# A change to a kernel

A Trainium2 kernel in Tile for eight cores. Each change is traced through the code before it is run; then its result is given, and at the end why.

## The inputs

From the reference program:

~~~python
D_MODEL = 2048
BATCH = 1
SEQ = 512
DEPTH = 1
CHUNK = 64
HEAD_DIM = 64
EPS = 1e-5
A_Q_HEADS = 16
A_KV_HEADS = 4
A_GROUP = A_Q_HEADS // A_KV_HEADS
A_WINDOW = 128
A_PREV_CHUNKS = A_WINDOW // CHUNK - 1
A_WIDTH = A_Q_HEADS * HEAD_DIM
A_KV_WIDTH = A_KV_HEADS * HEAD_DIM
B_HEADS = 16
B_PREV_CHUNKS = 8
B_REL_CLIP = 256
B_WIDTH = B_HEADS * HEAD_DIM
IN_WIDTH = A_WIDTH + 2 * A_KV_WIDTH + 3 * B_WIDTH
D_FF = 4 * D_MODEL
NEG_INF = -1e30
kernel_name = "gated_chunk_hybrid_swa_relbias_encoder"
_drawn_inputs = setup_float32
def setup_float32(seed: int = 0) -> dict:
    key = jax.random.key(0)
    ks = jax.random.split(key, 16)
    f32 = jnp.float32
    def w(k, shape, fan_in):
        return jax.random.normal(k, shape, f32) * (fan_in ** -0.5)
    return {
        "x": jax.random.normal(ks[0], (BATCH, SEQ, D_MODEL), f32),
        "norm_mix_g": 1.0 + 0.05 * jax.random.normal(ks[1], (DEPTH, D_MODEL), f32),
        "w_in": w(ks[2], (DEPTH, D_MODEL, IN_WIDTH), D_MODEL),
        "a_sinks": 0.5 * jax.random.normal(ks[3], (DEPTH, A_KV_HEADS, A_GROUP), f32),
        "b_rel_bias": 0.1 * jax.random.normal(ks[4], (DEPTH, B_HEADS, 2 * B_REL_CLIP + 1), f32),
        "w_branch_a": w(ks[5], (DEPTH, A_WIDTH, D_MODEL), A_WIDTH),
        "w_branch_b": w(ks[6], (DEPTH, B_WIDTH, D_MODEL), B_WIDTH),
        "w_gate": w(ks[7], (DEPTH, D_MODEL, 2 * D_MODEL), D_MODEL),
        "w_out": w(ks[8], (DEPTH, D_MODEL, D_MODEL), D_MODEL),
        "norm_mlp_g": 1.0 + 0.05 * jax.random.normal(ks[9], (DEPTH, D_MODEL), f32),
        "w_mlp_in": w(ks[10], (DEPTH, D_MODEL, D_FF), D_MODEL),
        "w_mlp_out": w(ks[11], (DEPTH, D_FF, D_MODEL), D_FF),
        "norm_final_g": 1.0 + 0.05 * jax.random.normal(ks[12], (D_MODEL,), f32),
    }
def setup_float32(seed=0):
    import zlib
    import numpy as np
    out = dict(_drawn_inputs(seed))
    spreads = {}
    factors = {'norm_mix_g': 4.055, 'a_sinks': 52.776, 'b_rel_bias': 8.0, 'norm_mlp_g': 2.921}
    for name, (base, spread) in spreads.items():
        noise = np.random.default_rng([zlib.crc32(name.encode()), seed]).standard_normal(out[name].shape)
        drawn = base * np.exp(spread * noise) if base else spread * noise
        out[name] = __import__('jax').numpy.asarray(drawn.astype(out[name].dtype))
    for name, factor in factors.items():
        out[name] = (out[name] * factor).astype(out[name].dtype)
    return out
def setup_inputs():
    return {k: jnp.asarray(v).astype(jnp.bfloat16) for k, v in setup_float32(0).items()}
~~~

## The kernel

This version passes the check below.

~~~python
import numpy as np
import concourse.bass as bass
import concourse.tile as tile
from concourse import mybir
from concourse.libnrt import PhysicalAddress, get_dma_mask_from_physical, logical_to_physical_core_id
dt = mybir.dt
BF, F32 = dt.bfloat16, dt.float32
AF = mybir.ActivationFunctionType
OP = mybir.AluOpType
AX = mybir.AxisListType
ALL = ("core_a", "core_b", "hbm")
NEG = -1.0e30
EPS = 1e-5
def input_shard_spec():
    return {
        "x": (None, ALL, None),
        "b_rel_bias": (None, ALL, None),
        "w_branch_a": (None, None, ALL),
        "w_branch_b": (None, None, ALL),
        "w_out": (None, None, ALL),
        "norm_mlp_g": (None, ALL),
        "w_mlp_in": (None, None, ALL),
        "w_mlp_out": (None, ALL, None),
    }
def _consts():
    import ml_dtypes
    p = np.arange(128)[:, None]
    q = np.arange(128)[None, :]
    j = np.arange(256)[None, :]
    ident = (p == q).astype(np.float32)
    grp = (p // 8 == q // 8).astype(np.float32)
    dist = np.abs(127 - p - j + 128).astype(np.float32)
    lo = np.where(p >= 64, 64, 128)
    mask = np.where((j >= lo) & (j < lo + 128), 0.0, NEG).astype(np.float32)
    strip = np.zeros((128, 135), np.float32)
    strip[:, 7:135:8] = (p % 16 == np.arange(16)[None, :])
    c = np.concatenate([ident, grp, dist, mask, strip], axis=1)
    slopes = (2.0 ** (-8.0 * np.arange(1, 17) / 16)).astype(np.float32)
    return c.astype(ml_dtypes.bfloat16), -slopes.reshape(1, 16)
def kernel(tc, ins, outs):
    nc = tc.nc
    out = outs[0]
    G = [list(range(8))]
    cnp, snp = _consts()
    c_dram = nc.inline_tensor(cnp, name="kconsts")
    s_dram = nc.inline_tensor(snp, name="kslopes")
    rext_d = nc.dram_tensor("rext_scratch", [2, 640], BF)
    x = ins["x"][0]
    w_in = ins["w_in"][0]
    w_gate = ins["w_gate"][0]
    from contextlib import ExitStack
    with ExitStack() as es:
        wp = es.enter_context(tc.sbuf_pool(name="wp", bufs=1))
        cp = es.enter_context(tc.sbuf_pool(name="cp", bufs=1))
        ap_ = es.enter_context(tc.sbuf_pool(name="actp", bufs=1))
        ps = es.enter_context(tc.psum_pool(name="ps", bufs=1))
        att_stack = ExitStack()
        tp = att_stack.enter_context(tc.sbuf_pool(name="tp", bufs=1))
        early = ExitStack()
        ep = early.enter_context(tc.sbuf_pool(name="ep", bufs=1))
        PE, SP, POOL = mybir.EngineType.PE, mybir.EngineType.SP, mybir.EngineType.Pool
        ACT, DVE = mybir.EngineType.Activation, mybir.EngineType.DVE
        es.enter_context(tc.manual_schedule(engines={PE, SP, POOL, ACT, DVE}))
        def acc(shape, dtype=F32):
            return ps.tile(shape, dtype, name="bank", tag="bank", bufs=7)
        def obank():
            return ps.tile([128, 512], F32, name="obank", tag="obank", bufs=1)
        SYNC = mybir.DependencyInfo(mybir.DependencyClass.Sync, mybir.DependencyReason.DATA)
        paced = []
        def paced_load(dst, src, lag=3):
            d = nc.sync.dma_start(out=dst, in_=src)
            if len(paced) >= lag:
                tc.add_manual_dep(d.ins, paced[-lag].ins.name, SYNC, reason="pace")
            paced.append(d)
        xown = ep.tile([64, 2048], BF, name="xown")
        cst = cp.tile([128, 903], BF, name="cst")
        xsp = xown[:].rearrange("t (s c) -> t s c", s=4)
        xsrc = x.rearrange("t (s c) -> t s c", s=4)
        nc.sync.dma_start(out=xsp[:, :, 0:128], in_=xsrc[:, :, 0:128])
        grow = cp.tile([16, 128], BF, name="grow")
        nc.gpsimd.dma_start(out=grow[0:16], in_=ins["norm_mix_g"].rearrange("o (k p) -> (o k) p", p=128))
        nc.scalar.dma_start(out=xsp[:, :, 128:512], in_=xsrc[:, :, 128:512])
        pid = nc.sync.partition_id()
        pe_pid = nc.tensor.partition_id()
        ident = cst[:, 0:128]
        onesb = ep.tile([128, 128], BF, name="onesb")
        nc.vector.memset(onesb[:], 1.0)
        nc.gpsimd.affine_select(out=ident, in_=onesb[:], compare_op=OP.is_equal, fill=0.0, base=0, pattern=[[-1, 128]], channel_multiplier=1)
        kvo = (pid // 2) * 64
        col = [(0, kvo + 1024, 64), (64, kvo + 1280, 64), (128, pid * 128, 128), (256, pid * 128 + 2560, 128),
               (384, pid * 128 + 1536, 128), (512, pid * 128 + 3584, 128)]
        wv = w_in.rearrange("(s j p) c -> j p s c", s=4, j=4, p=128)
        win = [ep.tile([128, 4, 640], BF, name=f"win{j}") for j in range(4)]
        tab = ep.tile([2, 513], BF, name="tab")
        win_d = [[] for _ in range(4)]
        def load_win(j, after=None, cols=slice(0, 6), ks=slice(0, 4)):
            for (d0, s0, n) in col[cols]:
                d = nc.sync.dma_start(out=win[j][:, ks, d0:d0 + n], in_=wv[j][:, ks, bass.ds(s0, n)])
                if after is not None:
                    tc.add_manual_dep(d.ins, after, SYNC, reason="pace")
                win_d[j].append(d.ins.name)
        wlate = wp.tile([128, 16384], BF, name="wlate")
        wg = wlate[:, 0:8192].rearrange("p (j k b c) -> p j k b c", j=4, k=4, b=2)
        wgv = w_gate.rearrange("(s j p) c -> j p s c", s=4, j=4, p=128)
        def wg_src(j, ab):
            return wgv[j][:, :, bass.ds(pid * 256 + 2048 * ab, 256)]
        nc.sync.dma_start(out=wg[:, 0, :, 0, :], in_=wg_src(0, 0))
        load_win(0, None, slice(0, 1))
        gmb = cp.tile([128, 2], BF, name="gmb")
        with nc.allow_non_contiguous_dma("256 gains"):
            nc.sync.dma_start(out=gmb[:], in_=ins["norm_mlp_g"][0].rearrange("(k p) -> p k", p=128))
        nc.sync.dma_start(out=tab[:], in_=ins["b_rel_bias"][0])
        warm = ep.tile([128, 512], BF, name="warm")
        nc.vector.memset(warm[:], 0.0)
        tiny = cp.tile([128, 1], F32, name="tiny")
        nc.vector.memset(tiny[:], 1.0)
        epst = cp.tile([128, 1], F32, name="epst")
        nc.vector.memset(epst[:], EPS)
        pba = tp.tile([128, 8, 256], BF, name="pba")
        nc.vector.memset(pba[:, :, 0:64], 0.0)
        nc.scalar.activation(tiny[:], tiny[:], AF.Sqrt)
        wps = obank()
        for _ in range(2):
            nc.tensor.matmul(wps[:], lhsT=warm[:, 0:128], rhs=warm[:], start=True, stop=True)
        xr0 = acc([128, 256], BF)
        spst = acc([128, 80])
        sps = spst[:, 0:64]
        nc.tensor.matmul(spst[:, 64:80], lhsT=grow[0:16], rhs=ident[0:16, 0:16], start=True, stop=True)
        gT16 = cp.tile([128, 16], F32, name="gT16")
        nc.vector.tensor_copy(gT16[:], spst[:, 64:80])
        for b in range(4):
            nc.tensor.transpose(xr0[:, 64 * b:64 * b + 64], xown[:, 512 * b:512 * b + 128], ident[0:64, 0:64])
        for _ in range(4):
            nc.tensor.matmul(wps[:], lhsT=warm[:, 0:128], rhs=warm[:], start=True, stop=True)
        xrp = acc([128, 3, 4, 64], BF)
        gT = gT16[:].rearrange("p (s j) -> p j s", j=4)
        x0v = xr0[:, 0:256].rearrange("p (s t) -> p s t", s=4)
        raws = [ep.tile([128, 2, 64], BF, name=f"raw{n}") for n in range(2)]
        raw_d = None
        for n in range(2):
            raw_0, raw_d = raw_d, nc.vector.tensor_tensor(raws[n][:], x0v[:, 2 * n:2 * n + 2], gT[:, 0, 2 * n:2 * n + 2].unsqueeze(2).to_broadcast([128, 2, 64]), op=OP.mult)
        ss2 = cp.tile([64, 3], F32, name="ss2")
        junk = win[3][0:64].rearrange("p k c -> p (k c)")
        jv = junk[:, 0:2048].rearrange("t (s c) -> t s c", s=4)
        c2 = 2048.0 ** -0.5
        nc.scalar.activation(jv[:, :, 0:128], xsp[:, :, 0:128], AF.Square, scale=c2, accum_out=ss2[:, 0:1])
        nc.scalar.activation(jv[:, :, 128:352], xsp[:, :, 128:352], AF.Square, scale=c2, accum_out=ss2[:, 1:2])
        nc.vector.tensor_tensor_reduce(out=jv[:, :, 352:512], in0=xsp[:, :, 352:512], in1=xsp[:, :, 352:512], scale=1.0, scalar=2048 * EPS,
                                       op0=OP.mult, op1=OP.add, accum_out=ss2[:, 2:3])
        rs = cp.tile([64, 1], F32, name="rs")
        nc.scalar.activation(ss2[:, 0:1], ss2[:, 0:1], AF.Identity, bias=ss2[:, 1:2])
        nc.scalar.activation(rs[:], ss2[:, 2:3], AF.Sqrt, scale=1.0 / 2048, bias=ss2[:, 0:1])
        xg = ep.tile([128, 4, 4, 64], F32, name="xg")
        def scale_g(j):
            nc.vector.tensor_tensor(xg[:, j], x0v if j == 0 else xrp[:, j - 1], gT[:, j].unsqueeze(2).to_broadcast([128, 4, 64]), op=OP.mult)
        nc.vector.reciprocal(rs[:], rs[:])
        mk = ep.tile([64, 2, 64], BF, name="mk")
        nc.vector.tensor_scalar_mul(mk[:, 0], ident[0:64, 0:64], rs[:, 0:1])
        nc.vector.scalar_tensor_tensor(out=mk[:, 1], in0=ident[0:64, 0:64], scalar=rs[:, 0:1], in1=mk[:, 0], op0=OP.mult, op1=OP.subtract)
        xraw = ap_.tile([128, 2, 2, 8, 64], BF, name="xraw", tag="ag", bufs=8)
        rr = ap_.tile([128, 8, 128], F32, name="rr", tag="ag", bufs=8)
        rt = ep.tile([128, 64], F32, name="rt")
        rext = ep.tile([2, 640], BF, name="rext")
        eb = tp.tile([128, 2, 512], BF, name="eb")
        xnT = [ap_.tile([128, 4, 8, 64], BF, name=f"xnT{j}", tag="ag", bufs=8) for j in range(1, 4)]
        xn0 = ap_.tile([128, 2, 2, 8, 64], BF, name="xnT0", tag="ag", bufs=8)
        pieces = [(xnT[j][:], j + 1) for j in range(3)]
        xrs = ep.tile([128, 16, 64], BF, name="xrs")
        gate = ap_.tile([128, 2, 2, 512], BF, name="gate")
        with tc.collective(replica_groups=G, shared_outs=[xraw[:, 0], xraw[:, 1], rr[:, :, 0:64]] + [t for t, _ in pieces], sems=6) as cc:
            for n in range(2):
                inc = cc.remote_dma_broadcast_einops(xraw[:, n], raws[n][:], remote_sem=cc.sems[n], repeat="R p k t -> S p k R t")
                cc.wait_inc(cc.sems[n], inc, acquire=[xraw[:, n]])
            d = nc.sync.dma_start(out=wg[:, 0, :, 1, :], in_=wg_src(0, 1))
            tc.add_manual_dep(d.ins, raw_0.ins.name, SYNC, reason="pace")
            load_win(0, raw_d.ins.name, slice(1, 2))
            load_win(0, raw_d.ins.name, slice(2, 3), slice(0, 2))
            gpart = [acc([128, 512]) for _ in range(4)]
            for gi, (g, n) in enumerate(((0, 0), (2, 0), (0, 1), (2, 1), (1, 0), (1, 1), (3, 0), (3, 1))):
                if gi == 1:
                    for j in range(1, 4):
                        for b in range(4):
                            nc.tensor.transpose(xrp[:, j - 1, b, :], xown[:, 512 * b + 128 * j:512 * b + 128 * j + 128], ident[0:64, 0:64])
                    for c in range(2):
                        nc.tensor.matmul(sps, lhsT=onesb[0:64, :], rhs=mk[:, c], start=(c == 0), stop=(c == 1))
                for k in range(2 * n, 2 * n + 2):
                    nc.tensor.matmul(gpart[g][:], lhsT=wg[:, 0, k, g % 2, 128 * (g // 2):128 * (g // 2) + 128],
                                     rhs=xraw[:, k // 2, k % 2], start=(k == 0), stop=(k == 3))
            rt_d = nc.scalar.copy(rt[:], sps)
            load_win(0, rt_d.ins.name, slice(2, 3), slice(2, 4))
            load_win(0, rt_d.ins.name, slice(3, 6))
            for j in range(1, 4):
                scale_g(j)
            gm = cp.tile([128, 2], F32, name="gm")
            nc.vector.tensor_copy(gm[:], gmb[:])
            inc = cc.remote_dma_broadcast_einops(rr[:, :, 0:64], rt[:], remote_sem=cc.sems[2], repeat="R p t -> S p R t")
            cc.wait_inc(cc.sems[2], inc, acquire=[rr[:, :, 0:64]])
            gate_i = rt_d.ins.name
            nc.gpsimd.tensor_tensor(xn0[:, 1, 1], xraw[:, 1, 1], rr[:, :, 0:64], op=OP.mult)
            for n, (dst, j) in enumerate(pieces):
                o = ep.tile([128, 4, 64], BF, name=f"xo{n}")
                d = nc.gpsimd.tensor_tensor(o[:], xg[:, j], rt[:].unsqueeze(1).to_broadcast([128, 4, 64]), op=OP.mult)
                tc.add_manual_dep(d.ins, win_d[j - 1][(3, 1, 1)[n]], SYNC, reason="pace")
                inc = cc.remote_dma_broadcast_einops(dst, o[:], remote_sem=cc.sems[3 + n], repeat="R p k t -> S p k R t")
                cc.wait_inc(cc.sems[3 + n], inc, acquire=[dst])
                if n == 0:
                    for k in range(3):
                        nc.vector.tensor_tensor(xn0[:, k // 2, k % 2], xraw[:, k // 2, k % 2], rr[:, :, 0:64], op=OP.mult)
                    xrsv = xrs[:].rearrange("p (s j) t -> p j s t", j=4)
                    nc.scalar.copy(xrsv[:, 0], x0v)
                    nc.scalar.copy(xrsv[:, 1:4], xrp[:])
                    nc.scalar.activation(tiny[:], tiny[:], AF.Exp)
                    nc.vector.tensor_copy(rext[:, 0:256], tab[:, 512:513].to_broadcast([2, 256]))
                    nc.vector.tensor_copy(rext[:, 256:640], tab[:, 511:127:-1])
                    for g in range(4):
                        nc.vector.tensor_tensor(gate[:, g % 2, g // 2].rearrange("p (r t) -> p r t", r=8),
                                                gpart[g][:].rearrange("p (r t) -> p r t", r=8), rr[:, :, 0:64], op=OP.mult)
                    load_win(1, gate_i)
                    nc.sync.dma_start(out=rext_d[:, :], in_=rext[:])
                    load_win(2)
        def xnp(j, k, r=slice(0, 8)):
            return xn0[:, k // 2, k % 2, r] if j == 0 else xnT[j - 1][:, k, r]
        load_win(3)
        paced_load(wg[:, 1, :, 0, :], wg_src(1, 0))
        for h in range(2):
            nc.sync.dma_start(out=eb[:, h, :], in_=bass.AP(rext_d, 640 * h, [[1, 128], [1, 512]]))
        nc.sync.dma_start(out=cst[:, 128:903], in_=c_dram[:, 128:903])
        gmh = cp.tile([128, 2], F32, name="gmh")
        nc.vector.tensor_scalar_mul(gmh[:], gm[:], 0.5)
        slope = cp.tile([128, 2], F32, name="slope")
        nc.sync.dma_start(out=slope[:], in_=s_dram[:, bass.ds(pid * 2, 2)].to_broadcast([128, 2]))
        sink_b = cp.tile([128, 2], BF, name="sink_b")
        nc.sync.dma_start(out=sink_b[:], in_=ins["a_sinks"].rearrange("o a b -> o (a b)")[:, bass.ds(pid * 2, 2)].to_broadcast([128, 2]))
        wmo = wlate[:].rearrange("p (k c) -> p k c", k=8)
        def load_wmo(a, b, lag, after=None):
            for i in range(a, b):
                kk, c = 2 * (i % 4), slice(1024 * (i // 4), 1024 * (i // 4) + 1024)
                paced_load(wmo[:, kk:kk + 2, c], ins["w_mlp_out"][0, 128 * kk:128 * kk + 256, c].rearrange("(k p) c -> p k c", p=128), lag)
                if after is not None:
                    tc.add_manual_dep(paced[-1].ins, after, SYNC, reason="pace")
        qa = tp.tile([128, 2, 512], BF, name="qa")
        qb = tp.tile([128, 2, 512], BF, name="qb")
        ka = tp.tile([128, 512], BF, name="ka")
        kb = tp.tile([128, 2, 512], BF, name="kb")
        vaT = tp.tile([128, 512], BF, name="vaT")
        half = bass.ds((pe_pid % 2) * 4, 4)
        kvs = cp.tile([128, 2, 256], BF, name="kvs")
        accs = [obank()[:, 0:256]] + [acc([128, 512])[:] for _ in range(4)]
        for j in range(4):
            wj = win[j]
            order = [(m, k) for m in range(5) for k in range(4)]
            if j == 0:
                order[0:8] = [(0, 0), (0, 1), (1, 0), (1, 1), (0, 3), (1, 3), (0, 2), (1, 2)]
            for m, k in order[:16]:
                nc.tensor.matmul(accs[m], lhsT=wj[:, k, 128 * m:128 * m + 128],
                                 rhs=xnp(j, k, half) if m == 0 else xnp(j, k), start=(j == 0 and k == 0), stop=(j == 3 and k == 3))
            for t in range(4):
                for k in range(4):
                    nc.tensor.matmul(accs[4][:, 128 * t:128 * t + 128], lhsT=xnp(j, k, slice(2 * t, 2 * t + 2)), rhs=wj[:, k, 512:640],
                                     start=(j == 0 and t == 0 and k == 0), stop=(j == 3 and t == 3 and k == 3))
        pkv, pqa, pkb, pqb, pvb = accs
        def dup(dst, src):
            nc.scalar.mul(dst[0:64].rearrange("p (t q) -> p t q", q=128)[:, :, ::-1], src.rearrange("p (t q) -> p t q", q=128), 0.125)
            nc.vector.tensor_copy(dst[64:128], dst[0:64])
        def split(dst, src):
            nc.scalar.copy(dst[0:64], src)
            nc.vector.tensor_tensor(dst[64:128], src, dst[0:64], op=OP.subtract)
        with tc.collective(replica_groups=G, shared_outs=[ka[:], vaT[:]], sems=1, stream="kv") as cc:
            split(kvs[:, 0, :], pkv[0:64, :])
            kv_d = nc.vector.tensor_copy(kvs[64:128, 1, :], pkv[64:128, :])
            for arm in tc.SwitchCoreId([POOL], n=128):
                me, base = arm.logical % 8, arm.logical - arm.logical % 8
                own = logical_to_physical_core_id(base + me, arm.node_id_4, trn_type="TRN2")
                cols = slice(256 * (me % 2), 256 * (me % 2) + 256)
                inc = 0
                for (o, i) in ((ka[:, cols], kvs[:, 0, :]), (vaT[64:128, cols], kvs[64:128, 1, :])):
                    for r in (me ^ 1, me):
                        dst = logical_to_physical_core_id(base + r, arm.node_id_4, trn_type="TRN2")
                        pa = PhysicalAddress.from_phys(dst, node_id=arm.node_id_4)
                        cc.remote_dma(o, i, remote_sem=cc.sems[0], pid=pa.pnc, routing_id=pa.rid,
                                      dma_engine_mask=get_dma_mask_from_physical(own, dst))
                        inc += bin(get_dma_mask_from_physical(dst, own)).count("1")
                cc.wait_inc(cc.sems[0], inc, acquire=[ka[:], vaT[:]])
        for h in range(2):
            dup(qa[:, h, :], pqa[64 * h:64 * h + 64, :])
        for ab in range(2):
            for j in range(1 if ab else 2, 4):
                paced_load(wg[:, j, :, ab, :], wg_src(j, ab))
                if len(paced) == 4:
                    tc.add_manual_dep(paced[-1].ins, kv_d.ins.name, SYNC, reason="pace")
        wbr = wlate[:, 8192:12288].rearrange("p (b k c) -> p b k c", b=2, k=8)
        for ab, wb_ in enumerate((ins["w_branch_a"], ins["w_branch_b"])):
            for hf in range(2):
                paced_load(wbr[:, ab, 4 * hf:4 * hf + 4], wb_[0, 512 * hf:512 * hf + 512].rearrange("(k p) c -> p k c", p=128))
        wo = wlate[:, 12288:16384].rearrange("p (k c) -> p k c", k=16)
        for hf in range(4):
            paced_load(wo[:, 4 * hf:4 * hf + 4], ins["w_out"][0, 512 * hf:512 * hf + 512].rearrange("(k p) c -> p k c", p=128))
        gf = cp.tile([128, 256], BF, name="gf")
        wmi = wp.tile([128, 16, 1024], BF, name="wmi")
        def load_wmi(kk, after=None, hf=1):
            dst = wmi[:, 2 * kk:2 * kk + 2, 512 * hf:512 * hf + 512]
            src = ins["w_mlp_in"][0, 256 * kk:256 * kk + 256, 512 * hf:512 * hf + 512].rearrange("(k p) c -> p k c", p=128)
            if after is None:
                paced_load(dst, src)
            else:
                paced.append(nc.sync.dma_start(out=dst, in_=src))
                tc.add_manual_dep(paced[-1].ins, after, SYNC, reason="pace")
        for kk in range(8):
            load_wmi(kk, hf=0)
        load_wmi(0)
        split(kb[:, 0, :], pkb[0:64, :])
        split(kb[:, 1, :], pkb[64:128, :])
        ea = tp.tile([128, 2, 256], F32, name="ea")
        def alibi(h):
            nc.vector.scalar_tensor_tensor(out=ea[:, h, :], in0=cst[:, 256:512], scalar=slope[:, h:h + 1], in1=cst[:, 512:768],
                                           op0=OP.mult, op1=OP.add)
        alibi(0)
        dup(qb[:, 0, :], pqb[0:64, :])
        alibi(1)
        dup(qb[:, 1, :], pqb[64:128, :])
        nc.vector.memset(eb[64:128, :, 448:512], NEG)
        sink = cp.tile([128, 2], F32, name="sink")
        nc.vector.tensor_copy(sink[:], sink_b[:])
        va = tp.tile([128, 4, 64], BF, name="va")
        vb = tp.tile([128, 4, 128], BF, name="vb")
        nc.scalar.copy(vb[:], pvb.rearrange("p (t c) -> p t c", t=4))
        def v_transposes():
            tva = acc([128, 4, 64], BF)
            for t in range(4):
                nc.tensor.transpose(tva[:, t, :], vaT[64:128, 128 * t:128 * t + 128], cst[64:128, 64:128])
            nc.vector.tensor_copy(va[:], tva[:])
        xT = cp.tile([128, 2, 512], BF, name="xT")
        xTv = xT[:].rearrange("p m (r t) -> p m r t", r=8)
        with tc.collective(replica_groups=G, shared_outs=[xT[:]], sems=1) as cc:
            inc = cc.remote_dma_broadcast_einops(xTv, xrs[:], remote_sem=cc.sems[0],
                                                 rearrange="R p (S m) t -> S p m R t")
            cc.wait_inc(cc.sems[0], inc, acquire=[xT[:]])
        xTg = cp.tile([128, 2, 512], F32, name="xTg")
        for m in range(2):
            nc.gpsimd.tensor_scalar_mul(xTg[:, m, :], xT[:, m, :], gm[:, m:m + 1])
        def gate_steps():
            for ab in range(2):
                for m in range(2):
                    pg = acc([128, 512])
                    for k in range(4, 16):
                        nc.tensor.matmul(pg[:], lhsT=wg[:, k // 4, k % 4, ab, 128 * m:128 * m + 128], rhs=xnp(k // 4, k % 4),
                                         start=(k == 4), stop=(k == 15))
                        if k == 15:
                            nc.vector.tensor_tensor(pg[:], pg[:], gate[:, ab, m, :], op=OP.add)
                            nc.scalar.activation(gate[:, ab, m, :], pg[:], AF.Tanh, scale=0.5)
                        yield
        gs = gate_steps()
        def gates(n):
            for _ in range(n):
                next(gs, None)
        gates(4)
        early.close()
        sp = att_stack.enter_context(tc.sbuf_pool(name="sp", bufs=2, reuse_waits="tile"))
        st = {}
        def score(t, i, part=(0, 1)):
            if i == 0 and 0 in part:
                st[t] = dict(mx=sp.tile([128, 4], F32, name="mx", bufs=4), sc=[], pT={})
            tok = slice(128 * t, 128 * t + 128)
            wa = 128 if t == 0 else 192
            w = wa if i < 2 else 128 * (t + 1)
            k0 = 128 * (t + 1) - wa
            mx = st[t]["mx"]
            h = i % 2
            q, e, ew = (qa, ea, 256) if i < 2 else (qb, eb, 512)
            rhs = ka[:, k0:k0 + w] if i < 2 else kb[:, h, 0:w]
            if 0 in part:
                s_ps = acc([128, 512])
                nc.tensor.matmul(s_ps[:, 0:w], lhsT=q[:, h, tok], rhs=rhs, start=True, stop=True)
                st[t][i] = s_ps
            if 1 not in part:
                return
            s_ps = st[t][i]
            s_sb = sp.tile([128, 512], F32, name="ssb", bufs=6)
            nc.vector.tensor_tensor_reduce(out=s_sb[:, 0:w], in0=s_ps[:, 0:w], in1=e[:, h, ew - w:ew], scale=1.0,
                                           scalar=sink[:, h:h + 1] if i < 2 else -3.0e38,
                                           op0=OP.add, op1=OP.max, accum_out=mx[:, i:i + 1])
            st[t]["sc"].append((s_sb, w))
        def exps(t):
            mx = st[t]["mx"]
            nm = sp.tile([128, 4], F32, name="nm", bufs=4)
            nc.vector.tensor_scalar_mul(nm[:], mx[:], -1.0)
            ds = sp.tile([128, 2], F32, name="dsink", bufs=4)
            nc.vector.tensor_tensor(ds[:], sink[:], nm[:, 0:2], op=OP.add)
            sm = sp.tile([128, 4], F32, name="sm", bufs=4)
            pbs = []
            for i in range(4):
                s_sb, w = st[t]["sc"][i]
                nb = (w + 127) // 128
                pb = pba[:, 2 * t + i] if i < 2 else sp.tile([128, 512], BF, name="pb", bufs=4)[:]
                nc.scalar.activation(pb[:, 128 * nb - w:128 * nb], s_sb[:, 0:w], AF.Exp, bias=nm[:, i:i + 1], accum_out=sm[:, i:i + 1])
                pbs.append((pb, nb))
            esk = sp.tile([128, 2], F32, name="esk", bufs=4)
            nc.scalar.activation(esk[:], ds[:], AF.Exp)
            st[t].update(pb=pbs, sm=sm, esk=esk)
        def scores(t):
            for i in range(4):
                score(t, i)
            exps(t)
        def ptrans(t, i):
            pb, nb = st[t]["pb"][i]
            pT_ps = acc([128, 4, 128], BF)
            for b in range(nb):
                nc.tensor.transpose(pT_ps[:, b, :], pb[:, 128 * b:128 * b + 128], ident)
            pT = sp.tile([128, 4, 128], BF, name="pT", bufs=6)
            nc.vector.tensor_copy(pT[:, 0:nb, :], pT_ps[:, 0:nb, :])
            st[t]["pT"][i] = pT
            if i == 1:
                sm = st[t]["sm"]
                nc.vector.tensor_tensor(sm[:, 0:2], sm[:, 0:2], st[t]["esk"][:], op=OP.add)
            if i == 2:
                rinv = sp.tile([128, 4], F32, name="rinv", bufs=4)
                nc.vector.reciprocal(rinv[:], st[t]["sm"][:])
                st[t]["rinv"] = rinv
        def pv(t, i):
            if i == 0:
                st[t]["o"] = obank()[:, 0:256].rearrange("p (i d) -> p i d", i=4)
            o_ps, nb, h = st[t]["o"], st[t]["pb"][i][1], i % 2
            for b in range(nb):
                kt = t + 1 - nb + b
                v = va[:, kt, :] if i < 2 else vb[:, kt, 64 * h:64 * h + 64]
                nc.tensor.matmul(o_ps[:, i, :], lhsT=st[t]["pT"][i][:, b, :], rhs=v, start=(b == 0), stop=(b == nb - 1))
            if i == 3:
                rinv = st[t]["rinv"]
                o_sb = sp.tile([128, 4, 64], BF, name="o_sb")
                nc.vector.tensor_tensor(o_sb[:], o_ps, rinv[:].unsqueeze(2).to_broadcast([128, 4, 64]), op=OP.mult)
                st[t]["osb"] = o_sb
        attT = [ap_.tile([128, 8, 2, 128], BF, name=f"attT{t}", tag="ag", bufs=8) for t in range(4)]
        aos = [cp.tile([128, 2, 128], BF, name=f"ao{t}") for t in range(4)]
        def otrans(t):
            tpo = acc([128, 2, 128], BF)
            for b in range(2):
                nc.tensor.transpose(tpo[:, b, :], st[t]["osb"][:, 2 * b:2 * b + 2, :].rearrange("p a d -> p (a d)"), ident)
            nc.vector.tensor_copy(aos[t][:, :, ::-1], tpo[:])
        def send(cc, j, dst, src, repeat):
            inc = cc.remote_dma_broadcast_einops(dst, src, remote_sem=cc.sems[j], repeat=repeat)
            cc.wait_inc(cc.sems[j], inc, acquire=[dst])
        AGP = "R p m t -> S p R m t"
        score(0, 0)
        score(0, 1)
        for i in range(2):
            score(1, i, (0,))
        gates(4)
        score(0, 2)
        score(0, 3)
        exps(0)
        for i in range(2):
            score(1, i, (1,))
        gates(2)
        v_transposes()
        score(1, 2)
        score(1, 3)
        exps(1)
        gates(3)
        def att_step(n, fill):
            if n < 16:
                t, i = n // 4, n % 4
                ptrans(t, i)
                if t < 2:
                    score(t + 2, i)
                    if i == 3:
                        exps(t + 2)
            if n % 4 == 2:
                fill()
            if 2 <= n < 17:
                pv((n - 2) // 4, (n - 2) % 4)
            if n % 4 != 2:
                fill()
        def att_out(cc, t, j):
            otrans(t)
            send(cc, j, attT[t][:], aos[t][:], AGP)
        mgT = [cp.tile([128, 8, 2, 128], BF, name=f"mgT{t}") for t in range(4)]
        hgT = [cp.tile([128, 8, 2, 128], BF, name=f"hgT{t}") for t in range(4)]
        def branch_mm(t, cc):
            yp = acc([128, 2, 2, 128])
            for ab in range(2):
                for m in range(2):
                    def mm():
                        for r in range(8):
                            if (t, ab, m, r) == (0, 1, 0, 5):
                                pv(3, 3)
                            nc.tensor.matmul(yp[:, ab, m, :], lhsT=wbr[:, ab, r, 128 * m:128 * m + 128],
                                             rhs=attT[t][:, r, ab, :], start=(r == 0), stop=(r == 7))
                    if t == 0:
                        att_step(14 + 2 * ab + m, mm)
                    else:
                        mm()
                    if (t, ab, m) == (0, 0, 0):
                        att_out(cc, 2, 2)
            return yp
        def branch_out(t, yp, cc):
            gy = sp.tile([128, 2, 2, 128], F32, name="gy")
            for ab in range(2):
                nc.vector.scalar_tensor_tensor(out=gy[:, ab], in0=gate[:, ab, :, 128 * t:128 * t + 128], scalar=1.0,
                                               in1=yp[:, ab], op0=OP.add, op1=OP.mult)
            mo = cp.tile([128, 2, 128], BF, name=f"mo{t}")
            d = nc.vector.tensor_tensor(mo[:], gy[:, 0], gy[:, 1], op=OP.add)
            send(cc, 4 + t, mgT[t][:], mo[:], AGP)
            for kk in {0: (1,), 3: (2, 3)}.get(t, ()):
                load_wmi(kk, d.ins.name)
        with tc.collective(replica_groups=G, shared_outs=[a[:] for a in attT + mgT + hgT], sems=12) as cc:
            for n in range(14):
                att_step(n, lambda: gates(3 if n < 8 else 2))
                if n in (6, 10):
                    att_out(cc, n // 4 - 1, n // 4 - 1)
            gates(64)
            for t in range(3):
                yp = branch_mm(t, cc)
                if t == 0:
                    att_out(cc, 3, 3)
                    att_stack.close()
                    sp = es.enter_context(tc.sbuf_pool(name="sp2", bufs=2, reuse_waits="tile"))
                branch_out(t, yp, cc)
            yp = branch_mm(3, cc)
            grpm = cp.tile([128, 128], F32, name="grpm")
            nc.vector.tensor_copy(grpm[:], cst[:, 128:256])
            hsend = cp.tile([128, 4, 256], BF, name="hsend")
            hbs = {}
            def htrans(t):
                tph = acc([128, 2, 128], BF)
                for m in range(2):
                    nc.tensor.transpose(tph[:, m, :], hbs[t][:, m, :], ident)
                nc.scalar.copy(hsend[:, t, :].rearrange("p (m c) -> p m c", m=2), tph[:])
            branch_out(3, yp, cc)
            for t in range(4):
                tok = slice(128 * t, 128 * t + 128)
                hp = acc([128, 2, 128])
                for m in range(2):
                    for k in range(16):
                        nc.tensor.matmul(hp[:, m, :], lhsT=wo[:, k, 128 * m:128 * m + 128], rhs=mgT[t][:, k // 2, k % 2, :],
                                         start=(k == 0), stop=(k == 15))
                if t > 0:
                    htrans(t - 1)
                ho = cp.tile([128, 2, 128], BF, name=f"ho{t}")
                for m in range(2):
                    nc.vector.scalar_tensor_tensor(out=ho[:, m, :], in0=hp[:, m, :], scalar=gmh[:, m:m + 1], in1=xTg[:, m, tok],
                                                   op0=OP.mult, op1=OP.add)
                hb = sp.tile([128, 2, 128], BF, name="hb")
                hb_last = nc.vector.scalar_tensor_tensor(out=hb[:], in0=hp[:], scalar=0.5, in1=xT[:, :, tok], op0=OP.mult, op1=OP.add)
                hbs[t] = hb
                send(cc, 8 + t, hgT[t][:], ho[:], AGP)
                for kk in {1: (4, 5), 2: (6,), 3: (7,)}.get(t, ()):
                    load_wmi(kk, hb_last.ins.name)
        load_wmo(0, 8, 3, hb_last.ins.name)
        nc.sync.dma_start(out=gf[:], in_=ins["norm_final_g"].rearrange("(o f n) -> o f n", f=8, o=1).to_broadcast([16, 8, 256]))
        hown = cp.tile([128, 4, 256], BF, name="hown")
        hss = cp.tile([128, 4], F32, name="hss")
        r2 = cp.tile([128, 4], F32, name="r2")
        vv = cp.tile([128, 4], F32, name="vv")
        hv = cp.tile([128, 2, 256], BF, name="hv")
        epsv = cp.tile([128, 1], F32, name="epsv")
        uTs, parts, reds, fins, fos, pairs = {}, {}, {}, {}, {}, {}
        def mlp_in(t, hfs=(0, 1)):
            if 0 in hfs:
                uTs[t] = sp.tile([128, 8, 128], BF, name="uT")
            uT = uTs[t]
            for hf in hfs:
                up = acc([128, 4, 128])
                for mm in range(4):
                    m = 4 * hf + mm
                    for k in range(16):
                        nc.tensor.matmul(up[:, mm, :], lhsT=wmi[:, k, 128 * m:128 * m + 128], rhs=hgT[t][:, k // 2, k % 2, :],
                                         start=(k == 0), stop=(k == 15))
                ur = sp.tile([128, 4, 128], F32, name="ur")
                nc.scalar.activation(ur[:], up[:], AF.Relu)
                nc.vector.tensor_tensor(uT[:, 4 * hf:4 * hf + 4, :], ur[:], ur[:], op=OP.mult)
        def own_send():
            with tc.collective(replica_groups=G, shared_outs=[hown[:]], sems=1) as cc:
                inc = cc.remote_dma_broadcast_einops(hown[:], hsend[:], remote_sem=cc.sems[0], rearrange="R (S p) t n -> S (p R) t n")
                cc.wait_inc(cc.sems[0], inc, acquire=[hown[:]])
        def own_sq():
            for t in range(4):
                jk = sp.tile([128, 256], BF, name="jk")
                nc.scalar.activation(jk[:], hown[:, t, :], AF.Square, accum_out=hss[:, t:t + 1])
            split_sum(hss, 4)
            sq = sp.tile([128, 1], F32, name="sq")
            nc.scalar.activation(sq[:], hss[:, 3:4], AF.Sqrt)
        def group_sum(dst, src):
            pair = pairs[id(src)]
            for c in range(2):
                nc.tensor.matmul(dst[:], lhsT=cst[:, 128:256], rhs=pair[:, c], start=(c == 0), stop=(c == 1))
        def split_sum(src, n):
            pair = sp.tile([128, 2, n], BF, name=f"pair{n}")
            nc.vector.tensor_copy(pair[:, 0], src[:])
            nc.vector.tensor_tensor(pair[:, 1], src[:], pair[:, 0], op=OP.subtract)
            pairs[id(src)] = pair
        def own_r2():
            hsp = acc([128, 4])
            group_sum(hsp, hss)
            nc.vector.tensor_scalar(out=vv[:], in0=hsp[:], scalar1=1.0 / 2048, scalar2=EPS, op0=OP.mult, op1=OP.add)
            nc.vector.reciprocal(r2[:], vv[:])
            nc.vector.tensor_scalar_mul(hv[:, 0, :], hown[:, 3, :], vv[:, 3:4])
            nc.vector.scalar_tensor_tensor(out=hv[:, 1, :], in0=hown[:, 3, :], scalar=vv[:, 3:4], in1=hv[:, 0, :], op0=OP.mult, op1=OP.subtract)
            nc.vector.tensor_scalar(out=epsv[:], in0=vv[:, 3:4], scalar1=vv[:, 3:4], scalar2=EPS, op0=OP.mult, op1=OP.mult)
        def mlp_out(t, mids={}, cc=None, slots=None, fin2=None):
            uT = uTs[t]
            part = sp.tile([128, 2048], BF, name="part")
            parts[t] = part
            for n in range(4):
                c0 = 512 * n
                o = 0
                for b, w in enumerate((256, 128, 128) if cc is not None and n == 3 else (512,)):
                    yp = acc([128, w])
                    for k in range(8):
                        if (n, b, k) in mids:
                            mids[n, b, k]()
                        nc.tensor.matmul(yp[:], lhsT=uT[:, k, :], rhs=wmo[:, k, c0 + o:c0 + o + w], start=(k == 0), stop=(k == 7))
                    cols = slice(c0 + o, c0 + o + w)
                    o += w
                    if (n + min(b, 1)) % 2 == 0:
                        nc.scalar.copy(part[:, cols], yp[:])
                    else:
                        nc.vector.tensor_copy(part[:, cols], yp[:])
                    if cc is not None:
                        q = slots[n + b]
                        inc = cc.remote_dma_broadcast_einops(q[:], part[:, cols], remote_sem=cc.sems[n + b],
                                                             rearrange="R (S p) n -> S (R p) n")
                        cc.wait_inc(cc.sems[n + b], inc, acquire=[q[:]])
            if cc is not None:
                fin_out(2, cc, cc.sems[6], fin2)
        def reduce_scatter(t):
            red = sp.tile([128, 256], BF, name="red")
            with tc.collective(replica_groups=G, shared_outs=[red[:]], shared_ins=[parts[t][:]], sems=1, stream="rs") as cc:
                inc = cc.remote_dma_broadcast_einops(red[:], parts[t][:], remote_sem=cc.sems[0],
                                                     reduce="R (S p) (f n) -> S (p f) n", op=OP.add, sizes={"p": 16, "f": 8})
                cc.wait_inc(cc.sems[0], inc, acquire=[red[:]], acquire_for_writing=[parts[t][:]])
            reds[t] = red
        def sum_slots(slots, ns, red):
            for n in ns:
                f0, o, w = ((0, 0, 512), (2, 0, 512), (4, 0, 512), (6, 0, 256), (7, 0, 128), (7, 128, 128))[n]
                for i in range((w + 255) // 256):
                    f, w_ = f0 + i, min(w, 256)
                    nc.tensor.matmul(red[:, o:o + w_], lhsT=cst[:, 775 - f:903 - f], rhs=slots[n][:, 256 * i:256 * i + w_],
                                     start=False, stop=(n == 5))
        def fin_h(t):
            hf_ = sp.tile([128, 256], F32, name="hfin")
            nc.vector.scalar_tensor_tensor(out=hf_[:], in0=reds[t][:], scalar=r2[:, t:t + 1], in1=hown[:, t, :], op0=OP.mult, op1=OP.add)
            jk = sp.tile([128, 256], BF, name="jk")
            fs = sp.tile([128, 1], F32, name="fs")
            nc.vector.tensor_tensor_reduce(out=jk[:], in0=hf_[:], in1=hf_[:], scale=1.0, scalar=0.0, op0=OP.mult, op1=OP.add, accum_out=fs[:])
            split_sum(fs, 1)
            fins[t] = (hf_, fs)
        def fin_norm(t):
            hf_, fs = fins[t]
            fp_ = acc([128, 1])
            group_sum(fp_, fs)
            fr = sp.tile([128, 1], F32, name="fr")
            nc.scalar.activation(fr[:], fp_[:], AF.Sqrt, scale=1.0 / 2048, bias=epst[:, 0:1])
            nc.vector.reciprocal(fr[:], fr[:])
            fo = sp.tile([128, 256], BF, name="fo")
            nc.vector.scalar_tensor_tensor(out=fo[:], in0=hf_[:], scalar=fr[:, 0:1], in1=gf[:], op0=OP.mult, op1=OP.mult)
            fos[t] = fo
        def fin_last():
            jk = sp.tile([128, 256], BF, name="jk")
            fs = sp.tile([128, 1], F32, name="fs")
            nc.scalar.activation(jk[:], red[:], AF.Square, accum_out=fs[:])
            pg = sp.tile([128, 256], F32, name="pg", bufs=1)
            nc.vector.tensor_tensor(pg[:], red[:], gf[:], op=OP.mult)
            fp_ = acc([128, 1])
            nc.tensor.matmul(fp_[:], lhsT=grpm[:], rhs=fs[:], start=True, stop=True)
            fr = sp.tile([128, 1], F32, name="fr")
            nc.scalar.activation(fr[:], fp_[:], AF.Sqrt, scale=1.0 / 2048, bias=epsv[:, 0:1])
            nc.vector.reciprocal(fr[:], fr[:])
            fo = sp.tile([128, 256], BF, name="fo")
            fins[3] = nc.vector.tensor_scalar_mul(fo[:], pg[:], fr[:, 0:1])
            fos[3] = fo
        def fin_tile():
            return sp.tile([128, 8, 256], BF, name="fin")
        def fin_gather(t, cc, sems, fin):
            for arm in tc.SwitchCoreId([POOL], n=128):
                me = arm.logical % 8
                phys = [logical_to_physical_core_id(arm.logical - me + r, arm.node_id_4, trn_type="TRN2") for r in range(8)]
                own, dst = phys[me], phys[0]
                pa = PhysicalAddress.from_phys(dst, node_id=arm.node_id_4)
                for h in range(2):
                    rows = slice(64 * h, 64 * h + 64)
                    cc.remote_dma(fin[rows, me, :], fos[t][rows], remote_sem=sems[h], pid=pa.pnc, routing_id=pa.rid,
                                  dma_engine_mask=get_dma_mask_from_physical(own, dst))
                if me == 0:
                    for h in range(2):
                        cc.wait_inc(sems[h], sum(bin(get_dma_mask_from_physical(q, dst)).count("1") for q in phys), acquire=[fin[64 * h:64 * h + 64]])
        def fin_out(t, cc, sem, fin):
            inc = cc.remote_dma_broadcast_einops(fin[:], fos[t][:], remote_sem=sem, repeat="R q n -> S q R n")
            cc.wait_inc(sem, inc, acquire=[fin[:]])
        def fin_store(t, fin):
            return nc.sync.dma_start(out=out[0, 128 * t:128 * t + 128, :].rearrange("(r p) (f n) -> (p f) r n", r=8, f=8), in_=fin[:])
        def fin_send(t):
            fin = fin_tile()
            if t == 3:
                nc.gpsimd.memset(fin[:], 0.0)
            with tc.collective(replica_groups=G, shared_outs=[fin[:]], sems=2 if t == 3 else 1, stream="fin") as cc:
                if t == 3:
                    fin_gather(t, cc, cc.sems, fin)
                else:
                    fin_out(t, cc, cc.sems[0], fin)
            if t < 3:
                fin_store(t, fin)
                return
            halves = out[0, 384:512, :].rearrange("(r h p) (f n) -> h (p f) r n", r=8, h=2, f=8)
            for h in range(2):
                nc.sync.dma_start(out=halves[h], in_=fin[64 * h:64 * h + 64])
        mlp_in(0, (0,))
        htrans(3)
        own_send()
        mlp_in(1, (0,))
        mlp_in(0, (1,))
        mlp_in(1, (1,))
        own_sq()
        mlp_out(0, {(2, 0, 0): own_r2})
        reduce_scatter(0)
        mlp_in(2)
        fin_h(0)
        mlp_out(1, {(2, 0, 0): lambda: fin_norm(0)})
        fin_send(0)
        reduce_scatter(1)
        mlp_in(3)
        fin_h(1)
        mlp_out(2, {(2, 0, 0): lambda: fin_norm(1)})
        fin_send(1)
        reduce_scatter(2)
        slots = [sp.tile([128, w], BF, name=f"slot{n}", bufs=1) for n, w in enumerate((512, 512, 512, 256, 128, 128))]
        fin2 = fin_tile()
        with tc.collective(replica_groups=G, shared_outs=[q[:] for q in slots] + [fin2[:]], sems=7) as cc:
            mlp_out(3, {(3, 0, 4): lambda: fin_h(2), (3, 1, 2): lambda: fin_norm(2)}, cc, slots, fin2)
        red = acc([128, 256])
        reds[3] = red
        for c in range(2):
            nc.tensor.matmul(red[:], lhsT=ident, rhs=hv[:, c, :], start=(c == 0), stop=False)
        sum_slots(slots, range(6), red)
        fin_last()
        d = fin_store(2, fin2)
        tc.add_manual_dep(d.ins, fins[3].ins.name, SYNC, reason='order')
        fin_send(3)
~~~

## The check

Each version is built for the chip and then run in the instruction-level simulator with its race detector on. The run must end, and the outputs must be finite and agree with the reference within bounds. A version can fail by a data race, a semaphore race, a deadlock, NaN or inf, wrong values, a read of memory that it has not written, or a refusal by the build. The simulator fills memory that was never written with NaN and refuses most reads of bytes that still belong to an earlier tile. Tile gives a tile its slot at its first write; tiles of one tag take their slots in the order in which the code first writes them, while other ready work may be reordered; a deadlock over slots is found when the kernel is built.

## Change 1, to the kernel above

~~~diff
--- before.py
+++ after.py
@@ -284,7 +284,7 @@
         for h in range(2):
             dup(qa[:, h, :], pqa[64 * h:64 * h + 64, :])
         for ab in range(2):
-            for j in range(1 if ab else 2, 4):
+            for j in range(1 if ab else 3, 4):
                 paced_load(wg[:, j, :, ab, :], wg_src(j, ab))
                 if len(paced) == 4:
                     tc.add_manual_dep(paced[-1].ins, kv_d.ins.name, SYNC, reason="pace")
@@ -314,13 +314,12 @@
         def alibi(h):
             nc.vector.scalar_tensor_tensor(out=ea[:, h, :], in0=cst[:, 256:512], scalar=slope[:, h:h + 1], in1=cst[:, 512:768],
                                            op0=OP.mult, op1=OP.add)
+        sink = cp.tile([128, 2], F32, name="sink")
+        nc.vector.tensor_copy(sink[:], sink_b[:])
         alibi(0)
         dup(qb[:, 0, :], pqb[0:64, :])
         alibi(1)
         dup(qb[:, 1, :], pqb[64:128, :])
-        nc.vector.memset(eb[64:128, :, 448:512], NEG)
-        sink = cp.tile([128, 2], F32, name="sink")
-        nc.vector.tensor_copy(sink[:], sink_b[:])
         va = tp.tile([128, 4, 64], BF, name="va")
         vb = tp.tile([128, 4, 128], BF, name="vb")
         nc.scalar.copy(vb[:], pvb.rearrange("p (t c) -> p t c", t=4))
@@ -442,6 +441,7 @@
         AGP = "R p m t -> S p R m t"
         score(0, 0)
         score(0, 1)
+        nc.vector.memset(eb[64:128, :, 448:512], NEG)
         for i in range(2):
             score(1, i, (0,))
         gates(4)
~~~

### Trace

1. The diff, hunk by hunk.
   - Hunk 1: the `ab == 0` range starts at 3 instead of 2. This touches `wg` (a view of `wlate` columns 0 to 8191), `paced`, and the fourth paced load's extra dependency.
   - Hunk 2: `sink` and its copy from `sink_b` move before `alibi(0)`, and the memset of `eb[64:128, :, 448:512]` leaves this place.
   - Hunk 3: that memset is put after `score(0, 1)` and before `score(1, i, (0,))`.

2. Hunk 1, loop by hand. The range is `range(1 if ab else 3, 4)`. For ab=0 it gives j=3; for ab=1 it gives j=1, 2, 3. Before the change, ab=0 gave j=2, 3. The issued loads are now (3,0), (1,1), (2,1), (3,1) as (j, ab). The load (2,0) is gone from the loop.

3. Does another line load (2,0)? The other uses of `wg_src` are:
   - `nc.sync.dma_start(out=wg[:, 0, :, 0, :], in_=wg_src(0, 0))`
   - `d = nc.sync.dma_start(out=wg[:, 0, :, 1, :], in_=wg_src(0, 1))`
   - `paced_load(wg[:, 1, :, 0, :], wg_src(1, 0))`

   The loaded set is therefore (0,0), (0,1), (1,0), (3,0), (1,1), (2,1), (3,1). That is seven of eight blocks, and (2,0) is missing.

4. Could those bytes be written under another name? The layout is `"p (j k b c) -> p j k b c"` with j=4, k=4, b=2, c=256, so j strides 2048, k strides 512 and b strides 256. Block (2,0) covers columns 4096–4351, 4608–4863, 5120–5375 and 5632–5887 of `wlate`. `wbr` is `wlate[:, 8192:12288]` and `wo` is `wlate[:, 12288:16384]`, so neither overlaps. `wmo` covers the whole tile, but its loads come from `load_wmo(0, 8, 3, hb_last.ins.name)`, after the attention and out projection. `wlate` is allocated once, in `wp` with bufs=1, and has no memset. Nothing writes these columns before `load_wmo`.

5. Who reads them? `gate_steps` runs `for k in range(4, 16)` with `lhsT=wg[:, k // 4, k % 4, ab, 128 * m:128 * m + 128]`.
   - The first trip is ab=0, m=0, k=4: block (1,0), loaded.
   - k=8 is block (2,0), columns 4096 to 4223 of `wlate`: unwritten.
   - k=8 to 11 read it for m=0 and again for m=1; k=12 to 15 read (3,0), loaded.

   `gates(4)` before `early.close()` consumes k=4 to 7. The second `gates(4)`, after `score(1, i, (0,))`, consumes k=8 to 11, the unwritten block. The read is unconditional, on every core and every schedule. No dependency could make it wait for `load_wmo`, whose trace position is later; the Tile order makes that write wait for these reads instead.

6. Does the pacing shift cause a cycle? `paced` holds 1 entry before the loop. The entries become (3,0) second, (1,1) third, (2,1) fourth. The fourth, previously (1,1), takes the sync dependency on `kv_d`, a vector copy traced earlier that needs only `pkv`. With lag 3, that load also waits for the second entry counting the list as it stood, `paced[-3]`, an older load. Both predecessors are earlier, so no cycle forms.

7. Does moving `sink` earlier read something unready? `sink_b` is written by the sync DMA right after `load_win(3)`, well before in trace order, and the first read of `sink` is in `score` part 1, later. The vector copy has a [128,2] BF input and F32 output in SBUF, which is legal. `alibi` needs `cst` and `slope`, whose loads are issued before `sink_b`. No vector instruction after the copy feeds that DMA, so no wait circle arises.

8. Does the moved memset still precede the readers of `eb`? `score(0, 0)` and `score(0, 1)` take `(qa, ea, 256)` since i < 2. The `eb` readers are i=2, 3, and the first is `score(0, 2)`, after the memset. For t=0, w=128, it reads columns 384 to 511, including the masked 448 to 511. The DMA into `eb` is traced earlier, so the memset follows it by Tile's tracked write order. `eb` lives in `tp`, which `early.close()` leaves open. This closes.

9. Consequence of step 5. The unwritten weights are NaN in the simulator; the product would put NaN in `pg`, then through `Tanh` into `gate` and on to the output. The faulty access itself comes before that: a matmul reading bytes that no instruction has written. Finite wrong values are not reached.

10. Forecast: hunks 2 and 3 hold, and the pacing holds. Hunk 1 leaves `wg[:, 2, :, 0, :]` without a load, so the version fails with certainty at k=8 of the first gate group by a read of never-written memory, ahead of the NaN it spreads.

Verdict before the run: it reads memory that it has not written, or goes out of bounds (chance of passing: 2 in 100).

### Result

The version read memory that it had not written, or went out of bounds.

~~~text
concourse.bass_interp.WorkerFailure: Worker process crashed during simulation: 3 (exit code 1), 5 (exit code 1), 7 (exit code 1)
Worker 3 raised RuntimeError: Attempt to read data for sbuf tensor wlate_132 (id: 15) accessed memory that's uninitialized
(The other workers' errors are in this exception's `raised`, and on stderr.)
~~~

## Trying a fix

Steps 3 to 5 found this fault. The message's sbuf tensor `wlate_132` is the tile `wlate`, of which `wg` is a view, and the uninitialized bytes fit block (2,0), which `range(1 if ab else 3, 4)` no longer loads. A repair has to load that block before `gate_steps` reads it; the range's start is the faulty line.

~~~diff
--- before.py
+++ after.py
@@ -285,5 +285,5 @@
             dup(qa[:, h, :], pqa[64 * h:64 * h + 64, :])
         for ab in range(2):
-            for j in range(1 if ab else 3, 4):
+            for j in range(1 if ab else 2, 4):
                 paced_load(wg[:, j, :, ab, :], wg_src(j, ab))
                 if len(paced) == 4:
~~~

With the start at 2, all eight blocks of `wg` are loaded, and the fourth paced load is again block (1,1), as in the passing kernel. What remains of the change is the earlier `sink` copy and the later `eb` memset. The memset still precedes `score(0, 2)`, the first reader of `eb`, and follows the DMA into it. The remaining risk is a wait circle from the new vector order, hidden so far by the first fault; none is visible. Chance of passing: 95 in 100.

The patched version passed the check.

The patch cures the fault: `paced_load` fills block (2,0) again before `gate_steps` reads it, and the check passed; the patched version was not run on a chip. It gives up the whole first hunk, as the loop is that of the kernel before the change. The moved `sink` copy and `eb` memset remain and passed together, so neither was tested alone. The wait circle that the forecast named as a risk did not appear.

## Why change 1 failed

The deciding rule is the check's own: a plain matmul's read of weights never written, as here, is refused, and waits cannot supply a load that does not exist. Before the change, the loop's start at 2 for `ab == 0` protected the matmuls that select j=2. By the code a chip would be harmed too: it would use leftover SBUF bytes as gate weights, and the block's contribution would be wrong (not run).

The trace in hindsight. Steps 2 to 5 decided it: the load list, the column arithmetic and the read at k=8. The message names the tensor, but neither the bytes nor the instruction. The patch differs only in the range's start, so the missing load of block (2,0) is borne out; before `load_wmo` only the matmuls of `gate_steps` with ab=0 and k=8 to 11 read that block.

In step 6, "The entries become (3,0) second, (1,1) third, (2,1) fourth" holds, since the sole earlier paced load is (1,0). The same step's "also waits for the second entry" is false: with three entries before the fourth load, `paced[-3]` is the first entry, (1,0). The no-cycle conclusion is unaffected by that slip, but the patched version restores the old loop, so no passing run tested the shifted pacing.

The moved `sink` copy and `eb` memset stand in the patched version, which supports steps 7 and 8. Step 7's "right after `load_win(3)`" is not exact: five other DMAs are issued between `load_win(3)` and the load of `sink_b`, but that load still precedes the copy, so the conclusion stands.

To carry over. When a change shortens the range of a load loop, list every block that the remaining loads cover and compare it with every block the matmul loop reads; a load moved elsewhere must actually appear there.
